# A change to a kernel

A Trainium2 kernel in Tile. Each change is traced through the code before it is run; then its result is given, and at the end why.

## The inputs

From the reference program:

~~~python
D_MODEL = 1024
BATCH = 1
SEQ = 512
DEPTH = 2
GRID_W = 64
CTX_LEN = 256
N_MIXERS = 2
NORM_EPS = 1e-6
FFN_HIDDEN = -(-8 * D_MODEL // (3 * 256)) * 256
LRU_WIDTH = D_MODEL
LRU_BLOCK = 256
LRU_BLOCKS = LRU_WIDTH // LRU_BLOCK
CONV_W = 4
CONV_LEFT = 1
RG_C = 8.0
MLA_HEADS = 8
Q_LORA = 384
KV_LORA = 256
QK_NOPE = 128
QK_ROPE = 64
V_HEAD = 128
SM_SCALE = (QK_NOPE + QK_ROPE) ** -0.5
Q_BLOCK = 128
ROPE_THETA = 10000.0
kernel_name = 'hybrid_rglru_mla_prefix_dit'
_drawn_inputs = setup_inputs
def setup_inputs(seed: int = 0) -> dict:
    key = jax.random.key(seed)
    ks = jax.random.split(key, 24)
    f32 = jnp.float32
    n_lru = (DEPTH + 1) // 2
    n_mla = DEPTH // 2
    r = LRU_WIDTH
    def nrm(k, shape, fan_in):
        return jax.random.normal(k, shape, f32) * fan_in ** -0.5
    def gain(k, shape):
        return 1.0 + 0.05 * jax.random.normal(k, shape, f32)
    a0 = jax.random.uniform(ks[14], (n_lru, 2, r), f32, 0.9, 0.999)
    s = a0 ** (1.0 / RG_C)
    lam = jnp.log(s) - jnp.log1p(-s)
    return {
        'x': jax.random.normal(ks[0], (BATCH, SEQ, D_MODEL), f32),
        'c': jax.random.normal(ks[1], (BATCH, D_MODEL), f32),
        'ctx': jax.random.normal(ks[2], (BATCH, CTX_LEN, D_MODEL), f32),
        'c_ctx': jax.random.normal(ks[3], (D_MODEL,), f32),
        'ada_w': nrm(ks[4], (DEPTH, D_MODEL, 6 * D_MODEL), D_MODEL),
        'ada_b': 0.01 * jax.random.normal(ks[5], (DEPTH, 6 * D_MODEL), f32),
        'norm_mix_g': gain(ks[6], (DEPTH, D_MODEL)),
        'norm_ffn_g': gain(ks[7], (DEPTH, D_MODEL)),
        'ffn_w_in': nrm(ks[8], (DEPTH, D_MODEL, 2 * FFN_HIDDEN), D_MODEL),
        'ffn_w_out': nrm(ks[9], (DEPTH, FFN_HIDDEN, D_MODEL), FFN_HIDDEN),
        'lru_w_in': nrm(ks[10], (n_lru, D_MODEL, 2 * r), D_MODEL),
        'lru_conv_w': nrm(ks[11], (n_lru, CONV_W, r), CONV_W),
        'lru_conv_b': 0.01 * jax.random.normal(ks[12], (n_lru, r), f32),
        'lru_gate_w': nrm(ks[13], (n_lru, 2, 2, LRU_BLOCKS, LRU_BLOCK, LRU_BLOCK), LRU_BLOCK),
        'lru_gate_b': 0.01 * jax.random.normal(ks[15], (n_lru, 2, 2, r), f32),
        'lru_lambda': lam,
        'lru_w_out': nrm(ks[16], (n_lru, r, D_MODEL), r),
        'mla_w_in': nrm(ks[17], (n_mla, D_MODEL, Q_LORA + KV_LORA + QK_ROPE), D_MODEL),
        'mla_q_norm_g': gain(ks[18], (n_mla, Q_LORA)),
        'mla_kv_norm_g': gain(ks[19], (n_mla, KV_LORA)),
        'mla_w_uq': nrm(ks[20], (n_mla, Q_LORA, MLA_HEADS * (QK_NOPE + QK_ROPE)), Q_LORA),
        'mla_w_ukv': nrm(ks[21], (n_mla, KV_LORA, MLA_HEADS * (QK_NOPE + V_HEAD)), KV_LORA),
        'mla_w_o': nrm(ks[22], (n_mla, MLA_HEADS * V_HEAD, D_MODEL), MLA_HEADS * V_HEAD),
        'final_norm_g': gain(ks[23], (D_MODEL,)),
    }
def setup_inputs(seed=0):
    import zlib
    import numpy as np
    out = dict(_drawn_inputs(seed))
    spreads = {}
    factors = {'norm_ffn_g': 2.865,
     'lru_conv_b': 2.921,
     'lru_gate_b': 8.0,
     'mla_q_norm_g': 8.0,
     'mla_kv_norm_g': 8.0}
    for name, (base, spread) in spreads.items():
        noise = np.random.default_rng([zlib.crc32(name.encode()), seed]).standard_normal(out[name].shape)
        drawn = base * np.exp(spread * noise) if base else spread * noise
        out[name] = jnp.asarray(drawn.astype(out[name].dtype))
    for name, factor in factors.items():
        out[name] = (out[name] * factor).astype(out[name].dtype)
    return out
~~~

## The kernel

This version passes the check below. Parts that the changes do not touch are left out, as marked.

~~~python
import math
from contextlib import ExitStack
import concourse.bass as bass
import concourse.tile as tile
from concourse import mybir
from concourse.masks import make_identity
from concourse._compat import with_exitstack
F32 = mybir.dt.float32
F32R = mybir.dt.float32r
AF = mybir.ActivationFunctionType
ALU = mybir.AluOpType
AX = mybir.AxisListType
P = 128
D = 1024
KT = D // P
SEQ = 512
CTX = 256
T = SEQ + CTX
NT = T // P
HID = 2816
EPS = 1e-6
HEADS = 8
NOPE = 128
ROPE = 64
SM_SCALE = (NOPE + ROPE) ** -0.5
LAT = slice(0, SEQ)
CTXS = slice(SEQ, T)
PARTS = (LAT, CTXS)
NB_W = 4
NB_RAW = 2
NB_ADA = 2
class Stream:
    def __init__(self, nc, raw_pool, w_pool):
        self.nc, self.raw_pool, self.w_pool = nc, raw_pool, w_pool
        self.loads, self.units = [], []
        self.loaded = self.split = self.base = 0
        self.raw, self.tiles, self.freed = {}, {}, set()
    def load(self, cols, emit):
        self.loads.append([cols, emit, 0])
        return len(self.loads) - 1
    def unit(self, load, n, pieces):
        self.units.append((load, n, pieces))
        self.loads[load][2] += 1
        return len(self.units) - 1
    def fill(self):
        while self.loaded < len(self.loads) and self.loaded < min(self.raw, default=self.loaded) + NB_RAW:
            cols, emit, _ = self.loads[self.loaded]
            t = self.raw_pool.tile([P, 2048], F32, name=f"raw{self.loaded}", tag="raw")
            emit(t)
            self.raw[self.loaded] = t
            self.loaded += 1
    def advance(self, limit=1 << 30):
        nc = self.nc
        while self.split < min(len(self.units), self.base + NB_W, limit):
            i = self.split
            load, n, pieces = self.units[i]
            raw = self.raw[load]
            hi = self.w_pool.tile([P, 1024], F32R, name=f"wh{i}", tag="wh")
            lo = self.w_pool.tile([P, 1024], F32R, name=f"wl{i}", tag="wl")
            for dst, src in pieces:
                nc.scalar.activation(dst(hi), src(raw), AF.Copy)
            for dst, src in pieces:
                nc.vector.tensor_tensor(dst(lo), src(raw), dst(hi).bitcast(F32), op=ALU.subtract)
            self.tiles[i] = (hi, lo)
            self.split += 1
            self.loads[load][2] -= 1
            if self.loads[load][2] == 0:
                del self.raw[load]
                self.fill()
    def get(self, i):
        return self.tiles[i]
    def done(self, i):
        self.freed.add(i)
        while self.base in self.freed:
            self.freed.discard(self.base)
            del self.tiles[self.base]
            self.base += 1
        self.advance()
HOOK = None
@with_exitstack
def kernel_body(ctx, tc, x, c, ctx_in, c_ctx, ada_w, ada_b, norm_mix_g, norm_ffn_g, ffn_w_in,
# ... lines 82 to 86 left out
    def hook(name, ap):
        if HOOK is not None:
            HOOK(nc, name, ap)
    const = ctx.enter_context(tc.tile_pool(name="const", bufs=1))
    raw_pool = ctx.enter_context(tc.tile_pool(name="raw", bufs=NB_RAW))
    w_pool = ctx.enter_context(tc.tile_pool(name="w", bufs=NB_W))
    big = ctx.enter_context(tc.tile_pool(name="big", bufs=1))
    tmp = ctx.enter_context(tc.tile_pool(name="tmp", bufs=2))
    hstack, adastack = ExitStack(), ExitStack()
    hpool = hstack.enter_context(tc.tile_pool(name="h0", bufs=1, side="right"))
    hh = hpool.tile([P, KT, T], F32R, name="hh0")
    hl = hpool.tile([P, KT, T], F32R, name="hl0")
    ada_pool = adastack.enter_context(tc.tile_pool(name="ada", bufs=NB_ADA, side="right"))
    psm = ctx.enter_context(tc.tile_pool(name="psm", bufs=3, space=bass.MemoryType.PSUM))
    psa = ctx.enter_context(tc.tile_pool(name="psa", bufs=1, space=bass.MemoryType.PSUM))
    psx = ctx.enter_context(tc.tile_pool(name="psx", bufs=1, space=bass.MemoryType.PSUM))
    def ps_main(name):
        return psm.tile([P, 1024], F32, name=name, tag="main")
    def ps_aux(name):
        return psx.tile([P, 512], F32, name=name, tag="aux")
    ident = const.tile([P, P], F32, name="ident")
    make_identity(nc, ident)
    ones = const.tile([P, P], F32, name="ones")
    nc.vector.memset(ones, 1.0)
    ctx.enter_context(tc.manual_schedule())
    rows_c = const.tile([16, P], F32, name="rows_c")
    rows_b = const.tile([P, P], F32, name="rows_b")
    rows_d = const.tile([101, P], F32, name="rows_d")
    nc.scalar.dma_start(rows_c[0:8, :], c.rearrange("o (k p) -> (o k) p", p=P))
    nc.scalar.dma_start(rows_c[8:16, :], c_ctx.rearrange("(k p) -> k p", p=P))
    xload = ExitStack()
    xpool = xload.enter_context(tc.tile_pool(name="xload", bufs=1))
    xtok = xpool.tile([P, NT, D], F32, name="xtok")
# ... lines 120 to 123 left out
    NQ, QK = 4, 2
    ada0_tiles = {}
    def ada0_load(q):
        for kq in range(KT // QK):
            t = xpool.tile([P, QK, 2, 256], F32, name=f"ada0_{q}_{kq}", tag="ada0", bufs=4)
            for ch in range(2):
                c0 = ch * D + q * 256
                nc.sync.dma_start(t[:, :, ch, :], ada_w[0, kq * QK * P:(kq + 1) * QK * P, c0:c0 + 256]
                                  .rearrange("(k p) n -> p k n", p=P))
            ada0_tiles[q, kq] = t
# ... lines 134 to 136 left out
    def ada_fill():
        while ada_state["loaded"] < len(adas) and ada_state["loaded"] < ada_state["used"] + NB_ADA:
            i = ada_state["loaded"]
            l, ch, k = adas[i]
            t = ada_pool.tile([P, 1024], F32, name=f"ada{i}", tag="ada")
            nc.scalar.dma_start(t, ada_w[l, k * P:(k + 1) * P, ch * D:(ch + 1) * D])
            ada_tiles[i] = t
            ada_state["loaded"] += 1
# ... lines 145 to 147 left out
    for lo_, hi_, src in (
        (0, 8, final_norm_g.rearrange("(r p) -> r p", p=P)),
        (8, 40, lru_conv_w.rearrange("o w (r p) -> (o w r) p", p=P)),
        (40, 48, lru_conv_b.rearrange("o (r p) -> (o r) p", p=P)),
        (48, 80, lru_gate_b.rearrange("o d g (r p) -> (o d g r) p", p=P)),
        (80, 96, lru_lambda.rearrange("o d (r p) -> (o d r) p", p=P)),
# ... lines 154 to 157 left out
    st = Stream(nc, raw_pool, w_pool)
    def flat(t):
        return t[:, :]
    def std_units(w, col0, ncols, row0=0, kt=KT, ucols=P):
        ln = st.load(kt * ncols, lambda t: nc.sync.dma_start(
            t[:, :kt * ncols].rearrange("p (k n) -> p k n", k=kt),
            w[row0:row0 + kt * P, col0:col0 + ncols].rearrange("(k p) n -> p k n", p=P)))
        ids = []
        for u in range(ncols // ucols):
            dst = lambda t: t[:, :kt * ucols].rearrange("p (k n) -> p k n", k=kt)
            src = lambda t, u=u: t[:, :kt * ncols].rearrange("p (k n) -> p k n", k=kt)[
                :, :, u * ucols:(u + 1) * ucols]
            ids.append(st.unit(ln, kt * ucols, [(dst, src)]))
        return ids
    u_units, gate_units = [None] * 4, [None] * 4
    g_units, lo_units = [[None] * 2 for _ in range(4)], [[None] * 2 for _ in range(4)]
    def lru_out_unit(n, half):
        return std_units(lru_w_out[0], half * 512, 512, row0=n * 256, kt=2, ucols=512)[0]
    def lru_gate_units(n):
        ids = []
        def emit(t):
            for d in range(2):
                for g in range(2):
                    nc.sync.dma_start(
                        t[:, (d * 2 + g) * 512:(d * 2 + g + 1) * 512].rearrange("p (k n) -> p k n", k=2),
                        lru_gate_w[0, d, g, n].rearrange("(k p) n -> p k n", p=P))
        ln = st.load(2048, emit)
        for d in range(2):
            ids.append(st.unit(ln, 1024, [(flat, lambda t, d=d: t[:, d * 1024:(d + 1) * 1024])]))
        return ids
    FILL = (
        ((("g", 0, 1),), (("g", 1, 0),), (("g", 1, 1),), (), ()),
        ((("o", 0, 0),), (("g", 2, 0),), (("o", 0, 1),), (("g", 2, 1),), ()),
        ((("o", 1, 0),), (("g", 3, 0),), (("o", 1, 1),), (), ()),
        ((("o", 2, 0),), (("g", 3, 1),), (), (("o", 2, 1),), ()),
    )
    def fill_units(f):
        kind, n, i = f
        if kind == "g":
            g_units[n][i], = std_units(lru_w_in[0], n * 256 + i * P, P)
        else:
            lo_units[n][i] = lru_out_unit(n, i)
    for n in range(4):
        u_units[n] = std_units(lru_w_in[0], D + n * 256, 256)
        if n == 0:
            fill_units(("g", 0, 0))
        for f in FILL[n][0]:
            fill_units(f)
        gate_units[n] = lru_gate_units(n)
        for fs in FILL[n][1:]:
            for f in fs:
                fill_units(f)
    for i in range(2):
        fill_units(("o", 3, i))
    HPH = (8, 8, 6)
    ffn_units = [[], []]
    def add_ffn(l):
        h0 = 0
        for nh in HPH:
            ins = []
            for j in range(0, nh, 2):
                gu = std_units(ffn_w_in[l], (h0 + j) * P, 256)
                uu = std_units(ffn_w_in[l], HID + (h0 + j) * P, 256)
                ins += [(gu[0], uu[0]), (gu[1], uu[1])]
            outs = []
            for m in range(0, KT, 2):
                outs += std_units(ffn_w_out[l], m * P, 256, row0=h0 * P, kt=nh)
            ffn_units[l].append((ins, outs))
            h0 += nh
    add_ffn(0)
    mla = {}
    def add_mla():
# ... lines 230 to 260 left out
        mla["wo"].append(wo_units(1))
    def wo_units(half):
        ids = []
        for q in range(2):
            ids += std_units(mla_w_o[0], q * 512, 512, row0=half * 512, kt=4, ucols=256)
        return ids
    add_mla()
    add_ffn(1)
    cols_b = const.tile([P, P], F32, name="cols_b")
    cols_d = const.tile([P, 101], F32, name="cols_d")
    csil = const.tile([P, KT, 32], F32, name="csil")
    dve.memset(csil, 0.0)
    srow = const.tile([16, P], F32, name="srow")
    act.activation(srow, rows_c, AF.Silu)
    pt = ps_aux("pt_c")
    pe.transpose(pt[:, :16], srow, ident[:16, :16])
    dve.tensor_copy(csil[:, :, 0], pt[:, 0:8])
    dve.tensor_copy(csil[:, :, 1], pt[:, 8:16])
    mod = const.tile([P, 2, 6, 2, KT], F32, name="mod")
    gm = const.tile([P, 4, 2, KT], F32, name="gm")
# ... lines 281 to 286 left out
    def ada0_step(q, kq):
        if kq == 0:
            ada_ps["q"] = psa.tile([P, 512], F32, name=f"psada0{q}", tag="ada")
        ps = ada_ps["q"]
        t = ada0_tiles.pop((q, kq)).rearrange("p k c n -> p k (c n)")
        for k2 in range(QK):
            k = kq * QK + k2
            for j in range(4):
                pe.matmul(ps[32 * j:32 * j + 32, :P], csil[:, k, :], t[:, k2, j * P:(j + 1) * P],
                          start=k == 0, stop=k == KT - 1)
    def ada0_evac(q):
        sb = tmp.tile([P, 256], F32, name=f"ada0sb{q}", tag="adasb", bufs=1)
        act.activation(sb[:, :P], ada_ps["q"][:, :P], AF.Copy)
        px = ps_aux(f"ada0x{q}")
        pe.transpose(px[:, :P], sb[:, :P], ident)
        pv = px[:, :P].rearrange("p (h j r) -> p h j r", h=2, j=2)
        for v in range(2):
            for ch in range(2):
                dve.tensor_tensor(mod[:, 0, ch, v, 2 * q:2 * q + 2], pv[:, ch, :, v],
                                  adab(0, ch)[:, 2 * q:2 * q + 2], op=ALU.add)
            dve.scalar_tensor_tensor(gm[:, 0, v, 2 * q:2 * q + 2], mod[:, 0, 1, v, 2 * q:2 * q + 2], 1.0,
                                     gcol(0)[:, 2 * q:2 * q + 2], op0=ALU.add, op1=ALU.mult)
# ... lines 309 to 311 left out
        i, l, ch, sb = ada_state["evac"]
# ... lines 313 to 320 left out
        if ch in (1, 4):
# ... lines 322 to 325 left out
    def ada_step(n=1):
        for _ in range(n):
            ada_evac()
            i = ada_state["used"]
            if i >= len(adas):
                return
            ada_fill()
            l, ch, k = adas[i]
            if k == 0:
                ada_ps[0] = psa.tile([P, 512], F32, name=f"psada{i}", tag="ada")
            ps = ada_ps[0]
            t = ada_tiles.pop(i)
            for j in range(4):
                pe.matmul(ps[32 * j:32 * j + 32, :256], csil[:, k, :], t[:, j * 256:(j + 1) * 256],
                          start=k == 0, stop=k == KT - 1)
            ada_state["used"] += 1
            if k == KT - 1:
                sb = tmp.tile([P, 256], F32, name=f"adasb{i}", tag="adasb", bufs=1)
                act.activation(sb, ps[:, :256], AF.Copy)
                ada_state["evac"] = (i, l, ch, sb)
    def ada_until(l, ch):
        n = (l * 6 + ch - 1) * KT - ada_state["used"]
        if n > 0:
            ada_step(n)
        if n >= 0:
            ada_evac()
    xT = big.tile([P, KT, T], F32, name="xT")
    ss6 = const.tile([P, NT], F32, name="ss6")
# ... lines 354 to 362 left out
    sp = const.tile([P, 16], F32, name="sp")
    lam = cols_d[:, 80:96]
    t1 = const.tile([P, 16], F32, name="t1")
    t2 = const.tile([P, 16], F32, name="t2")
    t3 = const.tile([P, 16], F32, name="t3")
# ... lines 368 to 375 left out
    for kk in (13, 11, 9, 7, 5, 3, 1):
# ... lines 377 to 381 left out
    m4 = const.tile([P, 16], F32, name="m4")
    p4 = const.tile([P, 16], F32, name="p4")
    m8 = const.tile([P, 16], F32, name="m8")
# ... lines 385 to 387 left out
    gbh = const.tile([P, 32], F32, name="gbh")
# ... lines 389 to 397 left out
    CTXG, LATG = (1, CTXS), (0, LAT)
    HALF0, HALF1 = (0, slice(0, 256)), (0, slice(256, SEQ))
    rst = const.tile([P, NT], F32, name="rst")
    acc = big.tile([P, T], F32, name="acc")
    def tiles_of(s):
        return range(s.start // P, s.stop // P)
    def rstd(ss, dst, n):
        dve.tensor_scalar(dst, ss, 1.0 / n, EPS, op0=ALU.mult, op1=ALU.add)
        act.activation(dst, dst, AF.Sqrt)
        dve.reciprocal(dst, dst)
    def col_rstd(sq, s, n, name):
        px = ps_aux(f"cst_{name}")
        r = tiles_of(s)
        for i, t in enumerate(r):
            pe.matmul(px[:, i:i + 1], sq[:, t * P:(t + 1) * P], ones[:, 0:1], start=True, stop=True)
        rstd(px[:, :len(r)], rst[:, r[0]:r[-1] + 1], n)
    def bcast(s, name, R, off):
        for i, t in enumerate(tiles_of(s)):
            dg = tmp.tile([P, P], F32, name=f"dg_{name}{t}", tag="dg")
            dve.tensor_scalar(dg, ident, rst[:, t:t + 1], None, op0=ALU.mult)
            pe.matmul(R[:, off + i * P:off + (i + 1) * P], ones, dg, start=True, stop=True)
    def norm_tile(k, w, l, ch, R, roff, group, hh, hl):
        v, s = group
        n = s.stop - s.start
        t = tmp.tile([P, T], F32, name=f"nt{w}_{k}_{s.start}", tag="nt")
        dve.scalar_tensor_tensor(t[:, :n], xT[:, k, s], gm[:, w, v, k:k + 1], R[:, roff:roff + n],
                                 op0=ALU.mult, op1=ALU.mult)
        act.activation(hh[:, k, s], t[:, :n], AF.Identity, bias=mod[:, l, ch, v, k:k + 1])
        dve.scalar_tensor_tensor(hl[:, k, s], t[:, :n], mod[:, l, ch, v, k:k + 1],
                                 hh[:, k, s].bitcast(F32), op0=ALU.add, op1=ALU.subtract)
    class Norm:
        def __init__(self, w, l, ch, group, hh, hl, name):
            self.a = (w, l, ch)
            self.group, self.h, self.name = group, (hh, hl), name
        def stats(self):
            col_rstd(acc, self.group[1], D, self.name)
        def spread(self):
            self.R = ps_aux(f"R_{self.name}")
            bcast(self.group[1], self.name, self.R, 0)
        def tiles(self, k0, k1):
            for k in range(k0, k1):
                norm_tile(k, *self.a, self.R, 0, self.group, *self.h)
    def boundary(last_group, na):
        n = len(last_group)
        i0, i1 = (0, 1) if n == 4 else (n // 4, n // 2)
        per = -(-KT // (n - i1 - 1)) if n - i1 > 1 else KT
        k = 0
        for i, f in enumerate(last_group):
            f()
            if i == i0:
                na.stats()
            if i == i1:
                na.spread()
            if i >= i1:
                na.tiles(k, min(KT, k + per))
                k = min(KT, k + per)
        na.tiles(k, KT)
    def entry(units, na, nb):
        hh, hl = na.h
        def mm(j, k, g):
            u, ps, off, _ = units[j]
            wh, wl = st.get(u)
            mm3(ps, wk(wh, k), wk(wl, k), hh[:, k], hl[:, k], [g[1]], k == 0, k == KT - 1, off)
        ja = [j for j in range(len(units)) if units[j][3]]
        for n, j in enumerate(ja):
# ... lines 463 to 466 left out
            if n == 1:
                nb.spread()
        for k in range(KT):
            nb.tiles(k, k + 1)
            for j in range(len(units)):
                mm(j, k, nb.group)
    def residual(m, ps, l, ch, group, stat):
        v, s = group
        dve.scalar_tensor_tensor(xT[:, m, s], ps[:, s], mod[:, l, ch, v, m:m + 1], xT[:, m, s],
                                 op0=ALU.mult, op1=ALU.add)
        if stat:
            if m == 0:
                act.activation(acc[:, s], xT[:, m, s], AF.Square)
            else:
                sq = tmp.tile([P, T], F32, name=f"sq{l}{ch}{m}{s.start}", tag="nt")
                act.activation(sq[:, s], xT[:, m, s], AF.Square)
                dve.tensor_tensor(acc[:, s], acc[:, s], sq[:, s], op=ALU.add)
    def mm3(ps, wh, wl, xh, xl, parts, first, last, off=0):
        for i, (a, b) in enumerate(((wh, xh), (wh, xl), (wl, xh))):
            for s in parts:
                pe.matmul(ps[:, off + s.start:off + s.stop], a, b[:, s],
                          start=first and i == 0, stop=last and i == 2)
    def wk(t, k, n=P):
        return t[:, k * n:(k + 1) * n]
    def prod(ps, unit, xh, xl, parts, kt=KT, off=0):
        wh, wl = st.get(unit)
        for k in range(kt):
            mm3(ps, wk(wh, k), wk(wl, k), xh[:, k], xl[:, k], parts, k == 0, k == kt - 1, off)
    SL = [LAT, CTXS]
# ... lines 496 to 498 left out
    Rs = acc
# ... lines 500 to 502 left out
    NKQ = KT // QK
    def first_mm(k, i):
        wh, wl = st.get(first3[i])
        mm3(p0[i], wk(wh, k), wk(wl, k), hh[:, k], hl[:, k], SL, k == 0, k == KT - 1)
# ... lines 507 to 511 left out
    for q in range(NQ):
        for k in (2 * q, 2 * q + 1):
            for g in (LATG, CTXG):
                norm_tile(k, 0, 0, 0, Rs, g[1].start, g, hh, hl)
# ... lines 516 to 532 left out
    lp = lru.enter_context(tc.tile_pool(name="lru", bufs=1))
    lt = lambda nm, tag, bufs, dt=F32, sh=T: lp.tile([P, sh] if isinstance(sh, int) else sh, dt,
                                                     name=nm, tag=tag, bufs=bufs)
    def conv(k, ps, uh, ul, kk):
        y = lt(f"yc{k}", "yc", 2)
        act.activation(y, ps[:, :T], AF.Identity, scale=convw(1, k), bias=convb(k))
        for a, b in ((0, SEQ), (SEQ, T)):
            for tap, o in ((0, -1), (2, 1), (3, 2)):
                s0, s1 = max(a, a - o), min(b, b - o)
                dve.scalar_tensor_tensor(y[:, s0:s1], ps[:, s0 + o:s1 + o], convw(tap, k), y[:, s0:s1],
                                         op0=ALU.mult, op1=ALU.add)
        act.activation(uh[:, kk, :], y, AF.Copy)
        dve.tensor_tensor(ul[:, kk, :], y, uh[:, kk, :].bitcast(F32), op=ALU.subtract)
        return y
    def lru_out(n, m, mt, group, stat=False):
        wh, wl = st.get(lo_units[n][m // 4])
        ps = ps_main(f"lo{n}_{m}")
        groups = (LATG, CTXG) if group is None else (group,)
        for k in range(2):
            o = k * 512 + (m % 4) * P
            mm3(ps, wh[:, o:o + P], wl[:, o:o + P], mt[0][:, k], mt[1][:, k],
                [g[1] for g in groups], k == 0, k == 1)
        for g in groups:
            residual(m, ps, 0, 2, g, stat)
    def gates(n, d, kk, uh, ul, yc):
        wh, wl = st.get(gate_units[n][d])
        tt = []
        for g in range(2):
            ps = ps_main(f"ga{n}{d}{kk}{g}")
            for k in range(2):
                o = (g * 2 + k) * 256 + kk * P
                mm3(ps, wh[:, o:o + P], wl[:, o:o + P], uh[:, k], ul[:, k], SL, k == 0, k == 1)
            th = lt(f"tg{n}{d}{kk}{g}", f"tg{g}", 2 - g)
            gi = (d * 2 + g) * 8 + 2 * n + kk
            act.activation(th, ps[:, :T], AF.Tanh, scale=0.5, bias=gbh[:, gi:gi + 1])
            tt.append(th)
        tr, ti = tt
        ci = d * 8 + 2 * n + kk
        cs = slice(ci, ci + 1)
        a = tmp.tile([P, T], F32, name=f"a{n}{d}{kk}", tag="nt")
        b = lt(f"b{n}{d}{kk}", "b", 3)
        act.activation(a, tr, AF.Exp, scale=m4[:, cs], bias=m4[:, cs])
        act.activation(b, tr, AF.Exp, scale=m8[:, cs], bias=m8[:, cs])
        act.activation(tr, tr, AF.Tanh, scale=p4[:, cs], bias=p4[:, cs])
        dve.scalar_tensor_tensor(b, b, 1.0, tr, op0=ALU.add, op1=ALU.mult)
        act.activation(b, b, AF.Sqrt, scale=0.25)
        dve.scalar_tensor_tensor(ti, ti, 1.0, yc[kk], op0=ALU.add, op1=ALU.mult)
        dve.tensor_tensor(b, b, ti, op=ALU.mult)
        if d == 0:
            dve.tensor_tensor_scan(b[:, CTXS], a[:, CTXS], b[:, CTXS], 0.0, op0=ALU.mult, op1=ALU.add)
            dve.tensor_tensor_scan(b[:, LAT], a[:, LAT], b[:, LAT], b[:, T - 1:T],
                                   op0=ALU.mult, op1=ALU.add)
        else:
            dve.tensor_tensor_scan(b[:, ::-1], a[:, ::-1], b[:, ::-1], 0.0, op0=ALU.mult, op1=ALU.add)
        return b
    gel = {}
    def gelu_of(n, kk, ps):
        ge = lt(f"gel{n}_{kk}", "gel", 4)
        act.activation(ge, ps[:, :T], AF.Gelu_apprx_tanh)
        gel[n, kk] = ge
        st.done(g_units[n][kk])
        ada_step()
    def g_unit(n, kk):
        ps = ps_main(f"g{n}_{kk}")
        prod(ps, g_units[n][kk], hh, hl, SL)
        gelu_of(n, kk, ps)
    def out_unit(n, half, mt):
        ada_until(0, 2)
        for m in range(half * 4, half * 4 + 4):
            lru_out(n, m, mt, None)
        st.done(lo_units[n][half])
        ada_step()
    prev = None
    for n in range(4):
        uh = lt(f"uh{n}", "uh", 1, F32R, [P, 2, T])
        ul = lt(f"ul{n}", "ul", 1, F32R, [P, 2, T])
        yc = []
        for kk in range(2):
# ... lines 611 to 617 left out
            if n:
                ada_step()
        fill = FILL[n]
        if n == 0:
            gelu_of(0, 0, p0[2])
        for f in fill[0]:
            g_unit(*f[1:]) if f[0] == "g" else out_unit(*f[1:], prev)
        fwd = {}
        for i, (d, kk) in enumerate(((0, 0), (0, 1), (1, 0), (1, 1))):
            b = gates(n, d, kk, uh, ul, yc)
            if d == 0:
                fwd[kk] = b
            else:
                dve.tensor_tensor(fwd[kk], fwd[kk], b, op=ALU.add)
                dve.tensor_tensor(gel[n, kk], fwd[kk], gel[n, kk], op=ALU.mult)
            if kk == 1:
                st.done(gate_units[n][d])
            for f in fill[1 + i]:
                g_unit(*f[1:]) if f[0] == "g" else out_unit(*f[1:], prev)
# ... lines 637 to 640 left out
        for kk in range(2):
            act.activation(mt[0][:, kk, :], gel[n, kk], AF.Copy)
            dve.tensor_tensor(mt[1][:, kk, :], gel[n, kk], mt[0][:, kk, :].bitcast(F32), op=ALU.subtract)
        prev = mt
# ... lines 645 to 648 left out
    nb = Norm(2, 0, 3, LATG, hh, hl, "f0b")
    def last_lru(m):
        lru_out(3, m, mt, LATG, True)
        if m % 4 == 3:
            st.done(lo_units[3][m // 4])
# ... lines 654 to 656 left out
    def ffn(l, na, nb, nxt):
# ... lines 658 to 660 left out
        hh, hl = na.h
        with ExitStack() as es:
            fp = es.enter_context(tc.tile_pool(name=f"ffn{l}", bufs=1))
            def pair_ps(nm):
                if l == 0:
                    return ps_main(nm + "g"), ps_main(nm + "u"), 0
                t = ps_main(nm)
                return t, t, SEQ
            for ph, (ins, outs) in enumerate(ffn_units[l]):
                nh = len(ins)
                ah = fp.tile([P, 8, T], F32R, name=f"ah{l}{ph}", tag="ah")
                al = fp.tile([P, 8, T], F32R, name=f"al{l}{ph}", tag="al")
# ... lines 673 to 689 left out
                for j, (gu, uu) in enumerate(ins):
# ... lines 691 to 699 left out
                    sg = fp.tile([P, T], F32, name=f"sg{l}{ph}{j}", tag="sg", bufs=2)
# ... lines 701 to 709 left out
                lastp = ph == len(ffn_units[l]) - 1
                def out_tile(m, groups, done):
                    ps = ps_main(f"fo{l}{ph}{m}")
                    prod(ps, outs[m], ah, al, [g[1] for g in groups], kt=nh)
                    for g in groups:
                        residual(m, ps, l, 5, g, lastp)
                    if done:
                        st.done(outs[m])
                        ada_step()
# ... lines 719 to 732 left out
    def mla_mix():
        es = ExitStack()
        mp = es.enter_context(tc.tile_pool(name="mla", bufs=1))
        cosb = mp.tile([P, SEQ], F32, name="cosb")
        sinb = mp.tile([P, SEQ], F32, name="sinb")
        nc.scalar.dma_start(cosb, rope_cos)
        nc.scalar.dma_start(sinb, rope_sin)
        kvh = mp.tile([P, 2, T], F32R, name="kvh")
        kvl = mp.tile([P, 2, T], F32R, name="kvl")
        cqh = mp.tile([P, 3, SEQ], F32R, name="cqh")
        cql = mp.tile([P, 3, SEQ], F32R, name="cql")
        ka = mp.tile([P, T], F32R, name="ka")
        kb = mp.tile([P, T], F32R, name="kb")
        es1 = ExitStack()
        m1 = es1.enter_context(tc.tile_pool(name="mla1", bufs=1))
        ckv = m1.tile([P, 2, T], F32, name="ckv")
        cq = m1.tile([P, 3, SEQ], F32, name="cq")
        akv = m1.tile([P, T], F32, name="akv")
        aq = m1.tile([P, SEQ], F32, name="aq")
        def evac_sq(dst, ps, n, accd, first):
            act.activation(dst, ps[:, :n], AF.Copy)
            if first:
                act.activation(accd, ps[:, :n], AF.Square)
            else:
                sq = tmp.tile([P, T], F32, name=f"sqm{n}", tag="nt")
                act.activation(sq[:, :n], ps[:, :n], AF.Square)
                dve.tensor_tensor(accd, accd, sq[:, :n], op=ALU.add)
        def norm_lat(src, accd, dh, dl, kt, n, g0, name, Rp):
            for k in range(kt):
                t = tmp.tile([P, T], F32, name=f"nl{name}{k}", tag="nt")
                dve.scalar_tensor_tensor(t[:, :n], src[:, k, :], cols_d[:, g0 + k:g0 + k + 1], Rp[:, :n],
                                         op0=ALU.mult, op1=ALU.mult)
                act.activation(dh[:, k, :], t[:, :n], AF.Copy)
                dve.tensor_tensor(dl[:, k, :], t[:, :n], dh[:, k, :].bitcast(F32), op=ALU.subtract)
# ... lines 767 to 774 left out
        def rope(xs, sh):
            dve.stream_shuffle(sh, xs, swap)
            dve.tensor_tensor(sh, sh, sinb, op=ALU.mult)
            dve.tensor_tensor(xs, xs, cosb, op=ALU.mult)
            dve.tensor_tensor(xs, xs, sh, op=ALU.add)
        def cq_unit(k):
            ps = ps_main(f"cq{k}")
            prod(ps, mla["cq"][k], hh, hl, [LAT])
            evac_sq(cq[:, k, :], ps, SEQ, aq, False)
            st.done(mla["cq"][k])
# ... lines 785 to 800 left out
        kro = m1.tile([P, T], F32, name="kro")
        ksh = m1.tile([P, SEQ], F32, name="ksh")
# ... lines 803 to 810 left out
        op = es.enter_context(tc.tile_pool(name="headout", bufs=1))
        es2 = ExitStack()
        hp = es2.enter_context(tc.tile_pool(name="heads", bufs=1))
# ... lines 814 to 817 left out
        def v_part(p, g):
# ... lines 819 to 821 left out
            vt[p, g] = [hp.tile([P, len(tiles), 256], F32R, name=f"v{s}{p}{g}", tag=f"v{s}{g}",
# ... lines 823 to 833 left out
        def split_ps(dh, dl, ps):
            act.activation(dh, ps, AF.Copy)
            dve.tensor_tensor(dl, ps, dh.bitcast(F32), op=ALU.subtract)
        def k_part(h):
            p, i = divmod(h, 2)
            wh, wl = st.get(mla["ukv"][p])
            ps = ps_main(f"k{h}")
            for k in range(2):
                o = k * 512 + i * 256
                mm3(ps, wh[:, o:o + P], wl[:, o:o + P], kvh[:, k], kvl[:, k], SL, k == 0, k == 1)
            kt_[h] = (hp.tile([P, T], F32R, name=f"kh{h}", tag="kh", bufs=2),
                      hp.tile([P, T], F32R, name=f"kl{h}", tag="kl", bufs=2))
            split_ps(*kt_[h], ps[:, :T])
            if i == 1:
                st.done(mla["ukv"][p])
        def q_part(h):
            p, i = divmod(h, 2)
            wh, wl = st.get(mla["uqn"][p])
            ps = ps_main(f"q{h}")
            for k in range(3):
                o = k * 256 + i * P
                mm3(ps, wh[:, o:o + P], wl[:, o:o + P], cqh[:, k], cql[:, k], [LAT], k == 0, k == 2)
            qt[h] = (hp.tile([P, SEQ], F32R, name=f"qh{h}", tag="qh", bufs=2),
                     hp.tile([P, SEQ], F32R, name=f"ql{h}", tag="ql", bufs=2))
            split_ps(*qt[h], ps[:, :SEQ])
            if i == 1:
                st.done(mla["uqn"][p])
        qr = {}
        def qr_part(p):
# ... lines 863 to 867 left out
            xs = tmp.tile([P, T], F32, name=f"qx{p}", tag="nt")
            sh = tmp.tile([P, T], F32, name=f"qs{p}", tag="nt")
            act.activation(xs[:, :SEQ], ps[:, :SEQ], AF.Copy)
            rope(xs[:, :SEQ], sh[:, :SEQ])
            for i in range(2):
                h = 2 * p + i
                r = slice(64 * i, 64 * i + 64)
                q = hp.tile([P, SEQ], F32R, name=f"qa{h}", tag="qa", bufs=3)
# ... lines 876 to 880 left out
        KC = ((0, 384, 0), (384, 768, 512))
        small = const.tile([P, 3, 8], F32, name="small")
        def scores(h, qb, i):
# ... lines 884 to 894 left out
            pr = hp.tile([P, 2, 384], F32, name=f"p{h}{qb}", tag="pr", bufs=2)
# ... lines 896 to 902 left out
        def trans(h, qb, pr):
            if qb % 2 == 0:
                pth[0] = (hp.tile([P, NT, 256], F32R, name=f"pth{h}{qb}", tag="pth", bufs=1),
                          hp.tile([P, NT, 256], F32R, name=f"ptl{h}{qb}", tag="ptl", bufs=1))
            ph_, pl_ = pth[0]
            ps = ps_main(f"t{h}{qb}")
            for kb_ in range(NT):
                pe.transpose(ps[:, kb_ * P:(kb_ + 1) * P],
                             pr[:, kb_ // 3, (kb_ % 3) * P:(kb_ % 3 + 1) * P], ident)
            o = (qb % 2) * P
            pv = ps[:, :T].rearrange("p (t n) -> p t n", n=P)
            split_ps(ph_[:, :, o:o + P], pl_[:, :, o:o + P], pv)
        def pv_part(h, half, px):
# ... lines 916 to 924 left out
            if half == 0:
                ot[h] = (op.tile([P, SEQ], F32R, name=f"oh{h}", tag="oh", bufs=4),
                         op.tile([P, SEQ], F32R, name=f"ol{h}", tag="ol", bufs=4))
            qs = slice(half * 256, half * 256 + 256)
            split_ps(ot[h][0][:, qs], ot[h][1][:, qs], ps[:, :256])
        def wo_tile(half, m, groups, done):
            u = mla["wo"][half][m // 2]
            wh, wl = st.get(u)
            ps = ps_main(f"wo{half}{m}")
            for k in range(4):
                o = k * 256 + (m % 2) * P
                oh, ol = ot[half * 4 + k]
                mm3(ps, wh[:, o:o + P], wl[:, o:o + P], oh, ol, [g[1] for g in groups], k == 0, k == 3)
            for g in groups:
                residual(m, ps, 1, 2, g, half == 1)
            if done and m % 2:
                st.done(u)
# ... lines 942 to 984 left out
        hpool = ctx.enter_context(tc.tile_pool(name="h1", bufs=1, side="right"))
        na2.h = nb2.h = (hpool.tile([P, KT, SEQ], F32R, name="hh1"), hpool.tile([P, KT, SEQ], F32R, name="hl1"))
# ... lines 987 to 991 left out
    class Final:
        def __init__(self, group, name):
            self.s, self.name = group[1], name
        def stats(self):
            col_rstd(acc, self.s, D, self.name)
            for k in range(KT):
                dve.tensor_scalar(xT[:, k, self.s], xT[:, k, self.s], fin_g[:, k:k + 1], None, op0=ALU.mult)
        def spread(self):
            for t in tiles_of(self.s):
                ps = ps_main(f"fin{t}")
                for k in range(KT):
                    pe.transpose(ps[:, k * P:(k + 1) * P], xT[:, k, t * P:(t + 1) * P], ident)
                o = raw_pool.tile([P, 2048], F32, name=f"fo{t}", tag="raw")[:, :D]
                act.activation(o, ps, AF.Copy, scale=rst[:, t:t + 1])
                nc.sync.dma_start(out[0, t * P:(t + 1) * P, :], o)
        def tiles(self, k0, k1):
            pass
    fa, fb = Final(HALF0, "fina"), Final(HALF1, "finb")
# ... lines 1010 to 1012 left out
_INS = ["x", "c", "ctx", "c_ctx", "ada_w", "ada_b", "norm_mix_g", "norm_ffn_g", "ffn_w_in", "ffn_w_out",
        "lru_w_in", "lru_conv_w", "lru_conv_b", "lru_gate_w", "lru_gate_b", "lru_lambda", "lru_w_out",
        "mla_w_in", "mla_q_norm_g", "mla_kv_norm_g", "mla_w_uq", "mla_w_ukv", "mla_w_o", "final_norm_g"]
_OUTS = [((1, 512, 1024), "float32")]
def _rope_tables():
    import numpy as np
    f = np.float32
    inv = (f(1.0) / (f(10000.0) ** (np.arange(0, 32, 2, dtype=f) / f(32)))).astype(f)
    tok = np.arange(SEQ)
    ang = [np.outer(inv, pos.astype(f)).astype(f) for pos in (tok // 64, tok % 64)]
    cos = np.concatenate([np.cos(a) for a in (ang[0], ang[0], ang[1], ang[1])]).astype(f)
    sin = np.concatenate([-np.sin(ang[0]), np.sin(ang[0]), -np.sin(ang[1]), np.sin(ang[1])]).astype(f)
    return (np.ascontiguousarray(np.concatenate([cos, cos])),
            np.ascontiguousarray(np.concatenate([sin, sin])))
def kernel(**inputs):
# ... lines 1028 to 1036 left out
    for name, a in given.items():
        arrays[f"in_{name}_dram"] = a
        args.append(nc.dram_tensor(f"in_{name}_dram", a.shape, _mybir.dt.from_np(a.dtype), kind="ExternalInput").ap())
    for i, (shape, dtype) in enumerate(_OUTS):
        dt = _mybir.dt.from_np(_np.dtype(dtype))
        args.append(nc.dram_tensor(f"out_{i}_dram", shape, dt, kind="ExternalOutput").ap())
# ... lines 1043 to 1047 left out
~~~

## The check

Each version is built for the chip and then run in the instruction-level simulator with its race detector on. The run must end, and the outputs must be finite and agree with the reference within bounds. A version can fail by a data race, a semaphore race, a deadlock, NaN or inf, wrong values, a read of memory that it has not written, or a refusal by the build. The simulator fills memory that was never written with NaN and refuses most reads of bytes that still belong to an earlier tile. Tile gives a tile its slot at its first write; tiles of one tag take their slots in the order in which the code first writes them, while other ready work may be reordered; a deadlock over slots is found when the kernel is built.

## Change 1, to the kernel above

~~~diff
--- before.py
+++ after.py
@@ -34,7 +34,7 @@
         self.nc, self.raw_pool, self.w_pool = nc, raw_pool, w_pool
         self.loads, self.units = [], []
         self.loaded = self.split = self.base = 0
-        self.raw, self.tiles, self.freed = {}, {}, set()
+        self.raw, self.tiles, self.freed, self.pending = {}, {}, set(), []
     def load(self, cols, emit):
         self.loads.append([cols, emit, 0])
         return len(self.loads) - 1
@@ -51,6 +51,7 @@
             self.loaded += 1
     def advance(self, limit=1 << 30):
         nc = self.nc
+        self.flush()
         while self.split < min(len(self.units), self.base + NB_W, limit):
             i = self.split
             load, n, pieces = self.units[i]
@@ -59,15 +60,26 @@
             lo = self.w_pool.tile([P, 1024], F32R, name=f"wl{i}", tag="wl")
             for dst, src in pieces:
                 nc.scalar.activation(dst(hi), src(raw), AF.Copy)
-            for dst, src in pieces:
-                nc.vector.tensor_tensor(dst(lo), src(raw), dst(hi).bitcast(F32), op=ALU.subtract)
             self.tiles[i] = (hi, lo)
             self.split += 1
-            self.loads[load][2] -= 1
-            if self.loads[load][2] == 0:
-                del self.raw[load]
-                self.fill()
+            self.pending.append(i)
+            if len(self.pending) > 1:
+                self._low(self.pending.pop(0))
+    def _low(self, i):
+        load, n, pieces = self.units[i]
+        raw, (hi, lo) = self.raw[load], self.tiles[i]
+        for dst, src in pieces:
+            self.nc.vector.tensor_tensor(dst(lo), src(raw), dst(hi).bitcast(F32), op=ALU.subtract)
+        self.loads[load][2] -= 1
+        if self.loads[load][2] == 0:
+            del self.raw[load]
+            self.fill()
+    def flush(self):
+        while self.pending:
+            self._low(self.pending.pop(0))
     def get(self, i):
+        if i in self.pending:
+            self.flush()
         return self.tiles[i]
     def done(self, i):
         self.freed.add(i)
@@ -109,13 +121,13 @@
     ones = const.tile([P, P], F32, name="ones")
     nc.vector.memset(ones, 1.0)
     ctx.enter_context(tc.manual_schedule())
-    rows_c = const.tile([16, P], F32, name="rows_c")
-    rows_b = const.tile([P, P], F32, name="rows_b")
-    rows_d = const.tile([101, P], F32, name="rows_d")
+    xload = ExitStack()
+    xpool = xload.enter_context(tc.tile_pool(name="xload", bufs=1))
+    rows_c = xpool.tile([16, P], F32, name="rows_c")
+    rows_b = xpool.tile([P, P], F32, name="rows_b")
+    rows_d = xpool.tile([101, P], F32, name="rows_d")
     nc.scalar.dma_start(rows_c[0:8, :], c.rearrange("o (k p) -> (o k) p", p=P))
     nc.scalar.dma_start(rows_c[8:16, :], c_ctx.rearrange("(k p) -> k p", p=P))
-    xload = ExitStack()
-    xpool = xload.enter_context(tc.tile_pool(name="xload", bufs=1))
     xtok = xpool.tile([P, NT, D], F32, name="xtok")
     for t in range(4):
         nc.sync.dma_start(xtok[:, t, :], x[0, t * P:(t + 1) * P, :])
@@ -185,30 +197,33 @@
         for d in range(2):
             ids.append(st.unit(ln, 1024, [(flat, lambda t, d=d: t[:, d * 1024:(d + 1) * 1024])]))
         return ids
-    FILL = (
-        ((("g", 0, 1),), (("g", 1, 0),), (("g", 1, 1),), (), ()),
-        ((("o", 0, 0),), (("g", 2, 0),), (("o", 0, 1),), (("g", 2, 1),), ()),
-        ((("o", 1, 0),), (("g", 3, 0),), (("o", 1, 1),), (), ()),
-        ((("o", 2, 0),), (("g", 3, 1),), (), (("o", 2, 1),), ()),
+    def o2(n, half):
+        return [("o", n, half, 0), ("o", n, half, 1)]
+    STEPS = (
+        [("g", 0, 1), (1, 0, 0), (2, 0, 0), ("g", 1, 0), (3, 0, 0), (1, 0, 1), (2, 0, 1), ("g", 1, 1),
+         (3, 0, 1), (1, 1, 0), (2, 1, 0), (1, 1, 1), (3, 1, 0), (2, 1, 1), (3, 1, 1)],
+        o2(0, 0) + [(1, 0, 0), (2, 0, 0), ("g", 2, 0), (3, 0, 0), (1, 0, 1), ("o", 0, 1, 0), (2, 0, 1),
+                    ("o", 0, 1, 1), (3, 0, 1), (1, 1, 0), (2, 1, 0), ("g", 2, 1), (3, 1, 0), (1, 1, 1),
+                    (2, 1, 1), (3, 1, 1)],
+        o2(1, 0) + [(1, 0, 0), (2, 0, 0), ("g", 3, 0), (3, 0, 0), (1, 0, 1), ("o", 1, 1, 0), (2, 0, 1),
+                    ("o", 1, 1, 1), (3, 0, 1), (1, 1, 0), (2, 1, 0), (3, 1, 0), (1, 1, 1),
+                    (2, 1, 1), (3, 1, 1)],
+        o2(2, 0) + [(1, 0, 0), (2, 0, 0), ("g", 3, 1), (3, 0, 0), (1, 0, 1), ("o", 2, 1, 0), (2, 0, 1),
+                    (3, 0, 1), (1, 1, 0), (2, 1, 0), (1, 1, 1), ("o", 2, 1, 1), (3, 1, 0),
+                    (2, 1, 1), (3, 1, 1)],
     )
-    def fill_units(f):
-        kind, n, i = f
-        if kind == "g":
-            g_units[n][i], = std_units(lru_w_in[0], n * 256 + i * P, P)
-        else:
-            lo_units[n][i] = lru_out_unit(n, i)
     for n in range(4):
         u_units[n] = std_units(lru_w_in[0], D + n * 256, 256)
         if n == 0:
-            fill_units(("g", 0, 0))
-        for f in FILL[n][0]:
-            fill_units(f)
-        gate_units[n] = lru_gate_units(n)
-        for fs in FILL[n][1:]:
-            for f in fs:
-                fill_units(f)
-    for i in range(2):
-        fill_units(("o", 3, i))
+            g_units[0][0], = std_units(lru_w_in[0], 0, P)
+        for f in STEPS[n]:
+            if f[0] == "g":
+                g_units[f[1]][f[2]], = std_units(lru_w_in[0], f[1] * 256 + f[2] * P, P)
+            elif f[0] == "o" and f[3] == 0:
+                lo_units[f[1]][f[2]] = lru_out_unit(f[1], f[2])
+            elif f == (1, 0, 0):
+                gate_units[n] = lru_gate_units(n)
+    lo_units[3] = [lru_out_unit(3, i) for i in range(2)]
     HPH = (8, 8, 6)
     ffn_units = [[], []]
     def add_ffn(l):
@@ -270,7 +285,7 @@
     cols_d = const.tile([P, 101], F32, name="cols_d")
     csil = const.tile([P, KT, 32], F32, name="csil")
     dve.memset(csil, 0.0)
-    srow = const.tile([16, P], F32, name="srow")
+    srow = xpool.tile([16, P], F32, name="srow")
     act.activation(srow, rows_c, AF.Silu)
     pt = ps_aux("pt_c")
     pe.transpose(pt[:, :16], srow, ident[:16, :16])
@@ -423,20 +438,28 @@
         dve.scalar_tensor_tensor(t[:, :n], xT[:, k, s], gm[:, w, v, k:k + 1], R[:, roff:roff + n],
                                  op0=ALU.mult, op1=ALU.mult)
         act.activation(hh[:, k, s], t[:, :n], AF.Identity, bias=mod[:, l, ch, v, k:k + 1])
-        dve.scalar_tensor_tensor(hl[:, k, s], t[:, :n], mod[:, l, ch, v, k:k + 1],
-                                 hh[:, k, s].bitcast(F32), op0=ALU.add, op1=ALU.subtract)
+        return lambda: dve.scalar_tensor_tensor(
+            hl[:, k, s], t[:, :n], mod[:, l, ch, v, k:k + 1], hh[:, k, s].bitcast(F32),
+            op0=ALU.add, op1=ALU.subtract)
     class Norm:
         def __init__(self, w, l, ch, group, hh, hl, name):
             self.a = (w, l, ch)
             self.group, self.h, self.name = group, (hh, hl), name
         def stats(self):
+            flush_acc()
             col_rstd(acc, self.group[1], D, self.name)
         def spread(self):
             self.R = ps_aux(f"R_{self.name}")
             bcast(self.group[1], self.name, self.R, 0)
         def tiles(self, k0, k1):
+            low = None
             for k in range(k0, k1):
-                norm_tile(k, *self.a, self.R, 0, self.group, *self.h)
+                nxt = norm_tile(k, *self.a, self.R, 0, self.group, *self.h)
+                if low:
+                    low()
+                low = nxt
+            if low:
+                low()
     def boundary(last_group, na):
         n = len(last_group)
         i0, i1 = (0, 1) if n == 4 else (n // 4, n // 2)
@@ -466,21 +489,30 @@
                 nb.stats()
             if n == 1:
                 nb.spread()
-        for k in range(KT):
-            nb.tiles(k, k + 1)
-            for j in range(len(units)):
-                mm(j, k, nb.group)
+        low = [None] * KT
+        for k in range(KT + 1):
+            if k < KT:
+                low[k] = norm_tile(k, *nb.a, nb.R, 0, nb.group, hh, hl)
+            if k:
+                low[k - 1]()
+                for j in range(len(units)):
+                    mm(j, k - 1, nb.group)
+    accs = []
+    def flush_acc():
+        while accs:
+            accs.pop(0)()
     def residual(m, ps, l, ch, group, stat):
         v, s = group
         dve.scalar_tensor_tensor(xT[:, m, s], ps[:, s], mod[:, l, ch, v, m:m + 1], xT[:, m, s],
                                  op0=ALU.mult, op1=ALU.add)
+        flush_acc()
         if stat:
             if m == 0:
                 act.activation(acc[:, s], xT[:, m, s], AF.Square)
             else:
                 sq = tmp.tile([P, T], F32, name=f"sq{l}{ch}{m}{s.start}", tag="nt")
                 act.activation(sq[:, s], xT[:, m, s], AF.Square)
-                dve.tensor_tensor(acc[:, s], acc[:, s], sq[:, s], op=ALU.add)
+                accs.append(lambda: dve.tensor_tensor(acc[:, s], acc[:, s], sq[:, s], op=ALU.add))
     def mm3(ps, wh, wl, xh, xl, parts, first, last, off=0):
         for i, (a, b) in enumerate(((wh, xh), (wh, xl), (wl, xh))):
             for s in parts:
@@ -511,8 +543,9 @@
     st.advance(3)
     for q in range(NQ):
         for k in (2 * q, 2 * q + 1):
-            for g in (LATG, CTXG):
-                norm_tile(k, 0, 0, 0, Rs, g[1].start, g, hh, hl)
+            lows = [norm_tile(k, 0, 0, 0, Rs, g[1].start, g, hh, hl) for g in (LATG, CTXG)]
+            for low in lows:
+                low()
         for i in range(3):
             first_mm(2 * q, i)
         if q + 2 < NQ:
@@ -554,29 +587,37 @@
                 [g[1] for g in groups], k == 0, k == 1)
         for g in groups:
             residual(m, ps, 0, 2, g, stat)
-    def gates(n, d, kk, uh, ul, yc):
+    gs = {}
+    def gates1(n, d, kk, uh, ul):
         wh, wl = st.get(gate_units[n][d])
-        tt = []
+        gs["t", d, kk] = tt = []
         for g in range(2):
             ps = ps_main(f"ga{n}{d}{kk}{g}")
             for k in range(2):
                 o = (g * 2 + k) * 256 + kk * P
                 mm3(ps, wh[:, o:o + P], wl[:, o:o + P], uh[:, k], ul[:, k], SL, k == 0, k == 1)
-            th = lt(f"tg{n}{d}{kk}{g}", f"tg{g}", 2 - g)
+            th = lt(f"tg{n}{d}{kk}{g}", f"tg{g}", 2)
             gi = (d * 2 + g) * 8 + 2 * n + kk
             act.activation(th, ps[:, :T], AF.Tanh, scale=0.5, bias=gbh[:, gi:gi + 1])
             tt.append(th)
-        tr, ti = tt
+        if kk == 1:
+            st.done(gate_units[n][d])
+    def gates2(n, d, kk, y):
+        tr, ti = gs["t", d, kk]
         ci = d * 8 + 2 * n + kk
         cs = slice(ci, ci + 1)
         a = tmp.tile([P, T], F32, name=f"a{n}{d}{kk}", tag="nt")
         b = lt(f"b{n}{d}{kk}", "b", 3)
+        gs["ab", d, kk] = (a, b)
+        act.activation(b, tr, AF.Exp, scale=m8[:, cs], bias=m8[:, cs])
         act.activation(a, tr, AF.Exp, scale=m4[:, cs], bias=m4[:, cs])
-        act.activation(b, tr, AF.Exp, scale=m8[:, cs], bias=m8[:, cs])
         act.activation(tr, tr, AF.Tanh, scale=p4[:, cs], bias=p4[:, cs])
+        dve.scalar_tensor_tensor(ti, ti, 1.0, y, op0=ALU.add, op1=ALU.mult)
         dve.scalar_tensor_tensor(b, b, 1.0, tr, op0=ALU.add, op1=ALU.mult)
+    def gates3(n, d, kk):
+        a, b = gs["ab", d, kk]
+        ti = gs["t", d, kk][1]
         act.activation(b, b, AF.Sqrt, scale=0.25)
-        dve.scalar_tensor_tensor(ti, ti, 1.0, yc[kk], op0=ALU.add, op1=ALU.mult)
         dve.tensor_tensor(b, b, ti, op=ALU.mult)
         if d == 0:
             dve.tensor_tensor_scan(b[:, CTXS], a[:, CTXS], b[:, CTXS], 0.0, op0=ALU.mult, op1=ALU.add)
@@ -584,7 +625,9 @@
                                    op0=ALU.mult, op1=ALU.add)
         else:
             dve.tensor_tensor_scan(b[:, ::-1], a[:, ::-1], b[:, ::-1], 0.0, op0=ALU.mult, op1=ALU.add)
-        return b
+            f = gs["ab", 0, kk][1]
+            dve.tensor_tensor(f, f, b, op=ALU.add)
+            dve.tensor_tensor(gel[n, kk], f, gel[n, kk], op=ALU.mult)
     gel = {}
     def gelu_of(n, kk, ps):
         ge = lt(f"gel{n}_{kk}", "gel", 4)
@@ -596,12 +639,13 @@
         ps = ps_main(f"g{n}_{kk}")
         prod(ps, g_units[n][kk], hh, hl, SL)
         gelu_of(n, kk, ps)
-    def out_unit(n, half, mt):
+    def out_part(n, half, part, mt):
         ada_until(0, 2)
-        for m in range(half * 4, half * 4 + 4):
+        for m in range(half * 4 + part * 2, half * 4 + part * 2 + 2):
             lru_out(n, m, mt, None)
-        st.done(lo_units[n][half])
-        ada_step()
+        if part == 1:
+            st.done(lo_units[n][half])
+            ada_step()
     prev = None
     for n in range(4):
         uh = lt(f"uh{n}", "uh", 1, F32R, [P, 2, T])
@@ -617,23 +661,19 @@
             st.done(u_units[n][kk])
             if n:
                 ada_step()
-        fill = FILL[n]
         if n == 0:
             gelu_of(0, 0, p0[2])
-        for f in fill[0]:
-            g_unit(*f[1:]) if f[0] == "g" else out_unit(*f[1:], prev)
-        fwd = {}
-        for i, (d, kk) in enumerate(((0, 0), (0, 1), (1, 0), (1, 1))):
-            b = gates(n, d, kk, uh, ul, yc)
-            if d == 0:
-                fwd[kk] = b
+        for f in STEPS[n]:
+            if f[0] == "g":
+                g_unit(*f[1:])
+            elif f[0] == "o":
+                out_part(*f[1:], prev)
+            elif f[0] == 1:
+                gates1(n, *f[1:], uh, ul)
+            elif f[0] == 2:
+                gates2(n, *f[1:], yc[f[2]])
             else:
-                dve.tensor_tensor(fwd[kk], fwd[kk], b, op=ALU.add)
-                dve.tensor_tensor(gel[n, kk], fwd[kk], gel[n, kk], op=ALU.mult)
-            if kk == 1:
-                st.done(gate_units[n][d])
-            for f in fill[1 + i]:
-                g_unit(*f[1:]) if f[0] == "g" else out_unit(*f[1:], prev)
+                gates3(n, *f[1:])
         if n < 3:
             mt = (lt(f"mh{n}", "mh", 1, F32R, [P, 2, T]), lt(f"ml{n}", "ml", 1, F32R, [P, 2, T]))
         else:
@@ -993,6 +1033,7 @@
         def __init__(self, group, name):
             self.s, self.name = group[1], name
         def stats(self):
+            flush_acc()
             col_rstd(acc, self.s, D, self.name)
             for k in range(KT):
                 dve.tensor_scalar(xT[:, k, self.s], xT[:, k, self.s], fin_g[:, k:k + 1], None, op0=ALU.mult)
~~~

### Trace

1. The hunks, in order.
- `Stream.__init__`, `advance`, `_low`, `flush`, `get`: the `lo` subtract of a weight unit runs one unit late. Touches tags `wh`, `wl` (4 slots each) and `raw` (2 slots).
- `rows_c`, `rows_b`, `rows_d`, `srow`: move from `const` to `xpool`, about 2 KiB per partition.
- `FILL` becomes `STEPS`: unit order and use order of gate, g and o units.
- `norm_tile`: returns a lambda for the `hl` write. `Norm.tiles`, `entry` and the first `q` loop call it later. Tag `nt` (pool `tmp`, 2 slots).
- `residual`: the `acc` add goes into `accs`. `flush_acc` is called in `residual`, `Norm.stats` and `Final.stats`. Tag `nt`.
- `gates` becomes `gates1/2/3`: tag `tg0`/`tg1` with 2 slots each, `b` with 3, `a` in `nt`, and the PSUM tag `main`.
- `out_unit` becomes `out_part`, in halves of two `m`.

2. Stream. Does a later `lo` lose its raw tile? On unit i, `hi` is written, i is appended, and `_low(i-1)` runs when two are pending. If i-1 was the last unit of load L and i is the first of L+1, then `self.raw[L+1]` must exist. `fill` keeps `min(raw) + NB_RAW` loads, so L and L+1 are both present. After `_low(i-1)`, L is deleted and L+2 is loaded before unit i+1 can need it. The last pending unit stays until `get` or the next `advance`; `get` has `if i in self.pending: self.flush()`, so no matmul is emitted before its `lo`. `done(i)` deletes `tiles[base]` only for units already fetched by `get`, hence flushed. Closed.

3. `rows_*` in `xpool`. Their writers (`nc.scalar.dma_start(rows_c...)`) keep the names and come after the new `xpool` line. `srow` is written by `act.activation(srow, rows_c, AF.Silu)` and read by the transpose that follows. The lines that close `xload` are left out. The growth is 2 KiB in one pool against the same taken from another. No fault shows.

4. `STEPS` against `NB_W = 4`. In n=0 the order is gate0, gate1, g10, g11. With gate0 as base all of gate0, gate1, g10, g11 fit. g10 is consumed first, and gate0 is freed at (1,0,1), before g11. In n=1 the units are gate0, gate1, g20, o01, then g21. g21 is wanted only after (1,0,1) has freed gate0, so the window gate1, g20, o01, g21 holds it. In n=3, gate0, gate1, g31, o21 fit. The unit order equals the first-use order in each list. Closed.

5. Gate tags. `b` has three slots: b00, b01 and b10 are live, and b11 is first written in (2,1,1), which follows (3,1,0) in all four lists. There `f = gs["ab", 0, kk][1]` is read for the last time in the `gel` multiply, so b00's slot is free. `tg` tiles of one step end in `gates3` (`ti`) or `gates2` (`tr`). At most one older pair is live at the next `gates1`, and two slots suffice. `a` in `nt`: (2,0,1) follows (3,0,0) and (2,1,1) follows (3,1,0), so one `a` is live at a time. `out_part` uses `stat=False`, so no `sq` sits in `nt` there. Reordering `a`, `b` and `ti` changes no operand. Closed.

6. First `q` loop. Two `norm_tile` calls take two `nt` slots, then both `low()` run before the next `k`. Two slots hold two tiles. Closed.

7. `entry`. Trip k=0 takes one slot. Trip k=1 takes the second and then runs `low[0]`. Trip k=2 reuses the slot of k=0, whose last reader `low[0]` is already issued. Trip k=8 runs `low[7]` only. `nb.stats()` empties `accs` beforehand. `low[k-1]()` precedes `mm(j, k-1, ...)`. Closed.

8. Lambda binding. `s`, `sq`, `t`, `k` and `v` are locals of one call of `residual` or `norm_tile`, so each lambda holds its own. Every reader of `acc` shown goes through a `stats` that first calls `flush_acc()`. Values are sound.

9. `residual` and `nt`, alone. At m=1, `sq1` takes a slot and its add waits in `accs`. At m=2, `flush_acc()` comes before `tmp.tile(... tag="nt")`, so `sq1` is read before `sq2` is written. One slot is held between calls.

10. That one held slot together with `Norm.tiles`: does a third `nt` tile come up? `boundary` interleaves them: `f()`, then at `i0` `na.stats()`, then from `i1` `na.tiles(k, min(KT, k + per))`. Take n=8: i0=2, i1=4, `per = -(-8 // 3)` = 3. Here `f` is a residual of the last group. `last_lru` calls `lru_out(3, m, mt, LATG, True)`, so `stat` is true.
- i=4: `f()` flushes the add of `sq3`, then ACT writes `sq4` into one `nt` slot, call it A. The add of `sq4` stays in `accs`.
- `na.stats()` ran only at i=2, so it does not flush here. `na.spread()` uses tag `dg` and PSUM, and does not flush.
- `na.tiles(0, 3)`: `norm_tile(0)` writes an `nt` tile into slot B. `low` is still None, so nothing is read out.
- `norm_tile(1)` comes next, before `low()` of tile 0. Its first write is `dve.scalar_tensor_tensor(t[:, :n], ...)`, which needs an `nt` slot. A belongs to `sq4`, whose reader, the `acc` add, is not yet issued. B belongs to tile 0, whose reader `low` comes after this instruction.

11. Can either slot be released? The `acc` add is emitted at the next `residual` (i=5), and `low` of tile 0 after `norm_tile(1)` returns. Both are VectorE instructions, later in code order than the waiting write. The Trainium skill's PSUM page states that VectorE's queue is strict FIFO, so a later instruction cannot pass the waiting one. The kernel runs under `tc.manual_schedule()`, so code order is taken as queue order. The write waits for a reader behind itself.

12. Is there a shape of `boundary` that avoids it? With n=4, i1=1 and `per` = 4, so at i=1 the same three tiles meet. The old code issued the `sq` add inside `residual` and each `hl` write inside `norm_tile`, so no tile stayed open across calls. The calling lines 654-656 are left out, but `boundary` has the only interleaving that `last_lru(m)` fits, and FFN and MLA residuals with `stat` meet the same pattern. With a scheduler free to hoist the ready `acc` add, the cycle would break; nothing printed shows such freedom under `manual_schedule`.

13. Weighing. The stream, the step lists, the gate tags and the lambda bindings close. The `nt` tag does not: a pending `sq` plus two norm tiles want three of two slots, on every order that keeps the code. It needs no particular timing, so the forecast is a slot deadlock, found at build, at the first `boundary` after the LRU mixer.

Verdict before the run: it deadlocks (chance of passing: 10 in 100).

### Result

The version deadlocked.

~~~text
DeadlockException: Deadlock detected!
Tile nt2_1_512_3028 (needed by I-3029, InstTensorScalarPtr from kernel.py::438) is waiting for a slot of tag 'nt' of pool 'tmp' (bufs=2); all of that tag's slots are held by nt2_0_512_3025, sq0240_3016.
Tile raw27_3307 (needed by I-3308, InstDMACopy from kernel.py::174) is waiting for a slot of tag 'raw' of pool 'raw' (bufs=2); all of that tag's slots are held by raw25_2782, raw26_3002.
Tile f000_3100 (needed by I-3103, InstMatmult from kernel.py::519) is waiting for a slot of tag 'main' of pool 'psm' (bufs=3); all of that tag's slots are held by lo3_5_3037, lo3_6_3060, lo3_7_3079.
If the tiles on a line above must be live at the same time, raise bufs= for their tag or give some of them another tag.
  line 1084, in kernel: with _tile.TileContext(nc) as tc:
~~~

## Trying a fix

Step 10 found this fault: `sq0240` is the pending `sq4`, `nt2_0_512` the tile in slot B, and `nt2_1_512` the write at line 438 without a slot. The `raw27` and `f000` lines follow from stalled VectorE readers. `Norm.tiles` must issue the pending add before its second tile.

~~~diff
--- before.py
+++ after.py
@@ -456,4 +456,5 @@
             for k in range(k0, k1):
                 nxt = norm_tile(k, *self.a, self.R, 0, self.group, *self.h)
+                flush_acc()
                 if low:
                     low()
~~~

With `sq4` in one slot, the first norm tile takes the other; `flush_acc()` then releases the first slot before the second norm tile is written. Later trips hold two tiles at most. `entry` gets an empty `accs` from `nb.stats()`. No space is added, and the `acc` additions keep their order. The risk is a fault hidden behind this build failure, in a left-out caller. Chance of passing: 84 in 100.

The patched version passed the check.

The run confirms that issuing the pending add before the second norm tile clears the build, and the check found no other fault; the patched version was not run on a chip. The patch cures the fault. `flush_acc()` after the first `norm_tile` gives up only part of the deferral: the add can no longer wait there for the next `residual`. That `entry` finds `accs` empty rests partly on the left-out lines 463-466.

## Why change 1 failed

The rule is the slot rule: a write that needs a slot cannot wait for readers that its own engine's queue holds behind it. It comes from the code and the message.

On a chip. The build stops while the instructions are being ordered, so no program exists and nothing reaches a chip.

The trace in hindsight. The forecast was right, and steps 10 and 11 decided it.

Step 4 is false in "The unit order equals the first-use order in each list": `lru_gate_units` registers gate1 directly after gate0, but its first use is (1,1,0), after g10 and g11 in n=0. The window still holds.

Step 8 is false in "Every reader of `acc` shown goes through a `stats`": `Rs = acc` is read by `norm_tile` in the first `q` loop, when `accs` is still empty.

Step 11 took code order as queue order under `manual_schedule`, and the result agrees. Step 12 claims too much in "FFN and MLA residuals with `stat` meet the same pattern": `Final.tiles` is `pass`, so a `boundary` that is given a `Final` writes no norm tile beside the pending `sq`. It also guessed past left-out calling lines; the failing run settles only the boundary named there, while the patched version passes with all of them.

To carry over. When a change defers the last reader of a pooled tile into a list or lambda, count the tiles of its tag that are still open at each write of that tag before the deferred reader is issued, here where `residual` and `Norm.tiles` interleave inside `boundary`, and compare with bufs.
